# A change to a kernel

A Trainium2 kernel in Tile for eight cores. Each change is traced through the code before it is run; then its result is given, and at the end why.

## The inputs

From the reference program:

~~~python
D_MODEL = 1024
BATCH = 1
SEQ = 256
DEPTH = 4
GRID_W = 64
CTX_LEN = 256
N_MIXERS = 3
N_HEADS = 16
HEAD_DIM = D_MODEL // N_HEADS
WIN_H = 8
WIN_W = 16
CONV_W = 3
POOL_WINDOWS = (2, 4, 8, 16)
N_POOL_GROUPS = len(POOL_WINDOWS)
POOL_GC = D_MODEL // N_POOL_GROUPS
D_FF = ((8 * D_MODEL // 3 + 255) // 256) * 256
N_MOD = 6
EPS = 1e-6
N_LAYERS_A = (DEPTH + 2) // 3
N_LAYERS_B = (DEPTH + 1) // 3
N_LAYERS_C = DEPTH // 3
kernel_name = "hybrid_natten_shortconv_pool_dit"
_drawn_inputs = setup_float32
def setup_float32(seed: int = 0) -> dict:
    key = jax.random.key(0)
    ks = jax.random.split(key, 20)
    D, F = D_MODEL, D_FF
    f32 = jnp.float32
    def nrm(k, shape, s):
        return jax.random.normal(k, shape, f32) * s
    return {
        "x": nrm(ks[0], (BATCH, SEQ, D), 1.0),
        "c": nrm(ks[1], (BATCH, D), 1.0),
        "ctx": nrm(ks[2], (BATCH, CTX_LEN, D), 1.0),
        "c_ctx": nrm(ks[3], (D,), 1.0),
        "adaln_w": nrm(ks[4], (DEPTH, D, N_MOD * D), 0.5 * D ** -0.5),
        "adaln_b": nrm(ks[5], (DEPTH, N_MOD * D), 0.02),
        "norm_mix_g": 1.0 + nrm(ks[6], (DEPTH, D), 0.05),
        "norm_ffn_g": 1.0 + nrm(ks[7], (DEPTH, D), 0.05),
        "ffn_w1": nrm(ks[8], (DEPTH, D, F), D ** -0.5),
        "ffn_w3": nrm(ks[9], (DEPTH, D, F), D ** -0.5),
        "ffn_w2": nrm(ks[10], (DEPTH, F, D), F ** -0.5),
        "na_w_qkv": nrm(ks[11], (N_LAYERS_A, D, 3 * D), D ** -0.5),
        "na_w_o": nrm(ks[12], (N_LAYERS_A, D, D), D ** -0.5),
        "na_rpb": nrm(ks[13], (N_LAYERS_A, N_HEADS, 2 * WIN_H - 1, 2 * WIN_W - 1), 0.2),
        "sc_w_in": nrm(ks[14], (N_LAYERS_B, D, 3 * D), D ** -0.5),
        "sc_conv_w": nrm(ks[15], (N_LAYERS_B, CONV_W, D), CONV_W ** -0.5),
        "sc_w_out": nrm(ks[16], (N_LAYERS_B, D, D), D ** -0.5),
        "pool_w": nrm(ks[17], (N_LAYERS_C, N_POOL_GROUPS, POOL_GC, POOL_GC), POOL_GC ** -0.5),
        "pool_scale": 1.0 + nrm(ks[18], (N_LAYERS_C, D), 0.1),
        "final_g": 1.0 + nrm(ks[19], (D,), 0.05),
    }
def setup_float32(seed=0):
    import zlib
    import numpy as np
    out = dict(_drawn_inputs(seed))
    spreads = {}
    factors = {'na_rpb': 8.0}
    for name, (base, spread) in spreads.items():
        noise = np.random.default_rng([zlib.crc32(name.encode()), seed]).standard_normal(out[name].shape)
        drawn = base * np.exp(spread * noise) if base else spread * noise
        out[name] = __import__('jax').numpy.asarray(drawn.astype(out[name].dtype))
    for name, factor in factors.items():
        out[name] = (out[name] * factor).astype(out[name].dtype)
    return out
def setup_inputs():
    return {k: jnp.asarray(v).astype(jnp.bfloat16) for k, v in setup_float32(0).items()}
~~~

## The kernel

This version passes the check below. Parts that the changes do not touch are left out, as marked.

~~~python
from concourse import mybir
import concourse.bass as bass
BF = mybir.dt.bfloat16
F32 = mybir.dt.float32
AL = mybir.AluOpType
AF = mybir.ActivationFunctionType
AX = mybir.AxisListType
GROUP = [list(range(8))]
S8 = ("core_a", "core_b", "hbm")
EPS = 1e-6
RS2 = (16 / 5) ** 2
T = 256
WINDOW = 5
NB = {"x": 2, "c": 2, "x0": 1, "x1": 1}
def home(s, t):
    return (s, t) if len(s) == 1 else ("x", int(s[1]))
def si_of(s):
    return 0 if s[0] == "x" else 1
def shifts(t):
    return 2 if t == 0 else 0
# ... lines 21 to 40 left out
def chain(a, b):
    yield from a
    return (yield from b)
def both(*gens):
    out, live = [None] * len(gens), list(enumerate(gens))
    while live:
        for i, g in list(live):
            try:
                next(g)
            except StopIteration as e:
                out[i] = e.value
                live.remove((i, g))
                continue
            yield
    return out
class K:
    def __init__(self, tc, ins, outs, pools):
        self.tc, self.nc, self.ins, self.outs = tc, tc.nc, ins, outs
        self.cst, self.wt, self.ex, self.ac, self.ps = pools
        self.n = 0
        self.cc, self.sems, self.wq, self.open = {}, {}, [], None
    def psum(self, shape, tag, dtype=F32):
        self.n += 1
        return self.ps.tile(shape, dtype, name=f"{tag}_{self.n}", tag=tag, bufs={"mm": 4, "big": 2, "msc": 2}[tag])
    def act(self, shape, tag, dtype=F32, bufs=None):
        self.n += 1
        kw = {} if bufs is None else {"bufs": bufs}
        return self.ac.tile(shape, dtype, name=f"{tag}_{self.n}", tag=tag, **kw)
    def raw(self, t):
        return t[:].bitcast(mybir.dt.int32)
    def chan(self, stream, outs, ring=None):
        self.shut(True)
        outs = list(outs)
        block = self.tc.collective(replica_groups=GROUP, shared_outs=[t[:] for t in outs], sems=ring or len(outs), stream=stream)
        cc = block.__enter__()
        self.open = stream, block, cc, outs
        self.cc[stream] = cc
        self.sems[stream] = list(cc.sems)[-len(outs):]
    def shut(self, wait):
        if self.open:
            _, block, cc, outs = self.open
            if wait:
                cc.wait_entry_barrier(synchronizes=[t[:] for t in outs])
            block.__exit__(None, None, None)
            self.open = None
    def exch(self, out, src, pattern, kind, stream):
        self.send(self.cc[stream], out, src, pattern, kind, stream)
        if self.open and self.open[0] == stream:
            self.shut(False)
    def send(self, cc, out, src, pattern, kind, stream):
        r = self.sems[stream].pop(0)
        inc = cc.remote_dma_broadcast_einops(self.raw(out), self.raw(src), remote_sem=r, **{kind: pattern})
        cc.wait_inc(r, inc, acquire=[out[:]])
    def gbuf(self, kind, s, t):
        self.n += 1
        w = 128 if kind in ("Go", "Z") else 130 + shifts(t)
        hs, ht = home(s, t)
        tag = "G2" if kind == "Gf" else kind
        return self.ex.tile([128, 8, w], BF, name=f"{kind}{s}_{self.n}", tag=f"{tag}{ht}_{hs}", bufs=2 if tag in ("Gm", "G2") else 1)
    def wdma(self, out, in_):
# ... lines 101 to 104 left out
        self.wq.append(i)
    def setup(self):
        nc, ins, cst = self.nc, self.ins, self.cst
# ... lines 108 to 110 left out
        self.adw = {}
        cT = cst.tile([128, 2], BF, name="cT")
        self.xl = {s: cst.tile([128, 2, 128], BF, name=f"xl_{s}") for s in "cx"}
# ... lines 114 to 123 left out
        self.W["qkv0"] = self.load_cols("wqkv0", ins["na_w_qkv"][0], 4, (1,))
# ... lines 125 to 131 left out
        self.W["qkv0"].update(self.load_cols("wqkv0", ins["na_w_qkv"][0], 4, (0, 2)))
# ... lines 133 to 139 left out
        idb = cst.tile([128, 128], BF, name="idb")
        nc.vector.tensor_copy(idb[:], idf[:])
# ... lines 142 to 145 left out
        self.idf, self.idb, self.ones = idf, idb, ones
        th = cst.tile([128, 2], F32, name="cth")
        nc.scalar.activation(th[:], cT[:], AF.Tanh, scale=0.5)
        hc = cst.tile([128, 2], F32, name="chalf")
        nc.vector.tensor_scalar(hc[:], cT[:], 0.5, None, AL.mult)
        sc = cst.tile([128, 2], BF, name="silu_c")
        nc.vector.scalar_tensor_tensor(sc[:], th[:], 1.0, hc[:], AL.add, AL.mult)
# ... lines 153 to 157 left out
    def residual_in(self, s):
        nc = self.nc
        pt = self.psum([128, 2, 128], "msc", BF)
        for t in range(2):
            nc.tensor.transpose(pt[:, t, :], self.xl[s][:, t, :], self.idb[:])
        yield
        for t in range(2):
            xt = self.act([128, 128], f"xT{t}_{s}", bufs=3)
            nc.vector.tensor_copy(xt[:], pt[:, t, :])
            self.xT[s, t] = xt[:]
            yield
    def vectors(self, V, n):
        nc, cst = self.nc, self.cst
        vps = self.psum([128, n], "msc", BF)
        nc.tensor.transpose(vps[:], V[:, :], self.idb[0:n, 0:n])
# ... lines 173 to 176 left out
    def vec2(self):
# ... lines 178 to 180 left out
        for i in range(3):
            self.nc.vector.tensor_scalar(self.taps[:, i, :], self.idb[:], self.VT2[:, 5 + i:6 + i], None, AL.mult)
        yield
    def load_adaln(self, l, a, b):
        d = self.adw.setdefault(l, {})
        for j in range(a, b):
            d[j] = self.wt.tile([128, 1024], BF, name=f"adw{l}_{j}", tag="adw", bufs=8)
# ... lines 188 to 190 left out
    def adaln(self, l, j0, j1):
        nc, n, adw = self.nc, (j1 - j0) * 2, self.adw[l]
        ps = self.psum([128, 8, n], "msc")
        for c in range(8):
            for j in range(j0, j1):
                nc.tensor.matmul(ps[:, c, (j - j0) * 2:(j - j0) * 2 + 2], lhsT=adw[j][:, c * 128:(c + 1) * 128],
                                 rhs=self.sc[:], start=True, stop=True)
        yield
        snd = self.ex.tile([128, 8, n], F32, name=f"mods{l}_{j0}")
        nc.vector.tensor_copy(snd[:], ps[:])
        rcv = self.modr[(l, j0)]
        self.exch(rcv, snd, "R p S f -> S p R f", "rearrange", "m")
# ... lines 203 to 206 left out
    def adaln_recv(self, l, j0, j1):
        nc, rcv, M = self.nc, self.modr[(l, j0)], self.M[l]
        nc.vector.tensor_reduce(M[:, j0:j1, :].rearrange("p j s -> p (j s)"), rcv[:].rearrange("p r n -> p n r"), axis=AX.X, op=AL.add)
        yield
        for s in range(2):
            nc.vector.tensor_tensor(M[:, j0:j1, s], M[:, j0:j1, s], self.VT[:, 4 + l * 6 + j0:4 + l * 6 + j1], AL.add)
        yield
        A = self.A[l]
        for jj in (1, 4):
            if j0 <= jj < j1:
                g = self.VT if jj == 1 else self.VT2
                nc.vector.tensor_scalar(A[:, jj, :], M[:, jj, :], 1.0, g[:, l:l + 1], AL.add, AL.mult)
        if j0 <= 5 < j1:
            nc.vector.tensor_scalar(A[:, 5, :], M[:, 5, :], 0.5, None, AL.mult)
        if l == 2 and j0 <= 2 < j1:
            nc.vector.tensor_scalar(A[:, 2, :], M[:, 2, :], self.VT2[:, 8:9], None, AL.mult)
# ... lines 223 to 247 left out
    def load_ffn(self, l):
        nc = self.nc
        w1 = self.wt.tile([128, 8, 352], BF, name=f"w1_{l}", tag="w1", bufs=2)
        w3 = self.wt.tile([128, 8, 352], BF, name=f"w3_{l}", tag="w3", bufs=2)
        w2 = self.wt.tile([128, 3, 1024], BF, name=f"w2_{l}", tag="w2", bufs=2)
        for h in range(4):
            for w, nm in ((w1, "ffn_w1"), (w3, "ffn_w3")):
                self.wdma(w[:, 2 * h:2 * h + 2, :], self.ins[nm][l, 256 * h:256 * h + 256].rearrange("(k p) c -> p k c", p=128))
        for k in range(3):
            m = 128 if k < 2 else 96
            for h in range(2):
                self.wdma(w2[0:m, k, 512 * h:512 * h + 512], self.ins["ffn_w2"][l, 128 * k:128 * k + m, 512 * h:512 * h + 512])
        return w1, w3, w2
    def bias_consts(self):
# ... lines 262 to 264 left out
        for half, dr0 in ((0, 5), (1, 4)):
            src = bass.AP(tensor=h[:, :, :, :].tensor, offset=dr0 * 31 - 48, ap=[[1, 64], [465, 4], [1, 219]])
            self.wdma(raw[half * 64:(half + 1) * 64], src)
        self.mask = mask = self.cst.tile([128, 64], BF, name="wmask")
        nc.gpsimd.memset(mask[:], 0.0)
        for half in range(2):
            m = mask[half * 64:(half + 1) * 64]
# ... lines 272 to 277 left out
        for half in range(2):
            fs = flip[:, half * 64:(half + 1) * 64]
            nc.gpsimd.affine_select(out=fs, in_=fs, compare_op=AL.not_equal, fill=1.0, base=-63 - 64 * half,
# ... lines 281 to 283 left out
    def biases(self):
        for lh in range(4):
            r = self.raw_b[:, lh, :]
            win = bass.AP(tensor=r.tensor, offset=r.offset, ap=[list(r.ap[0]), [31, 6], [1, 64]])
            self.nc.vector.tensor_tensor(self.B[:, lh], win, self.mask[:].unsqueeze(1).to_broadcast([128, 6, 64]), AL.add)
            yield
            if lh == 1:
                yield from self.pool_matrix()
    def pool_consts(self):
        nc, cst = self.nc, self.cst
        self.df = cst.tile([128, 2, T], F32, name="pm_d")
        nc.gpsimd.iota(self.df[:], pattern=[[-128, 2], [1, T]], base=0, channel_multiplier=-1, allow_small_or_imprecise_dtypes=True)
        self.ed = cst.tile([128, 2, 8], F32, name="pm_e")
        for i, (b, st) in enumerate(((0, 1), (8, -1))):
            nc.gpsimd.iota(self.ed[:, i, :], pattern=[[st, 8]], base=b, channel_multiplier=0, allow_small_or_imprecise_dtypes=True)
    def pool_scalars(self):
        nc, cst = self.nc, self.cst
        vp = nc.vector.partition_id()
        self.grp = vp // 2
        tab = cst.tile([128, 4, 4], F32, name="pm_tab")
        for w in range(4):
            h = float(1 << w)
            for i, v in enumerate((h, 1 - h, 2 * h, 0.5 / h)):
                nc.gpsimd.memset(tab[:, w, i:i + 1], v)
        self.tab = tab
    def pool_matrix(self):
        nc, cst = self.nc, self.cst
        self.pm_h = h = cst.tile([128, 4], F32, name="pm_h")
        nc.vector.tensor_copy(h[:].unsqueeze(1), self.tab[:, bass.ds(self.grp, 1), :])
        self.PM = cst.tile([128, 2, T], BF, name="PM")
        cnt = cst.tile([128, 2, 8], F32, name="pm_c")
        self.pm_i = inv = cst.tile([128, T], F32, name="pm_i")
        nc.vector.tensor_scalar(cnt[:], self.ed[:], h[:, 0:1], h[:, 2:3], AL.add, AL.min)
        nc.vector.tensor_copy(inv[:, 8:T - 8], h[:, 3:4].to_broadcast([128, T - 16]))
        nc.vector.reciprocal(inv[:, 0:8], cnt[:, 0, :])
        nc.vector.reciprocal(inv[:, T - 8:T], cnt[:, 1, :])
        yield
        for t in range(2):
            yield from self.pool_rows(t)
    def pool_rows(self, t):
        nc, h, inv = self.nc, self.pm_h, self.pm_i
        a = self.act([128, T], "pm_a", bufs=1)
        b = self.act([128, T], "pm_b", bufs=1)
        nc.vector.scalar_tensor_tensor(a[:], self.df[:, t, :], h[:, 0:1], inv[:], AL.is_le, AL.mult)
        yield
        nc.vector.scalar_tensor_tensor(b[:], self.df[:, t, :], h[:, 1:2], a[:], AL.is_ge, AL.mult)
        yield
        d, e = t * 128, (1 - t) * 128
# ... lines 332 to 346 stand in the diff
        nc.scalar.activation(sq[:], xT, AF.Square)
        yield
        if scale is not None:
            nc.vector.tensor_scalar(P[:, 0:128], xT, scale, None, AL.mult)
            yield
        return sq
    def norm_send(self, kind, s, t, P, sq):
        nc = self.nc
        pss = self.psum([128, 1], "msc")
        nc.tensor.matmul(pss[:], lhsT=sq[:], rhs=self.ones[:], start=True, stop=True)
        yield
        c = 128 + shifts(t)
        nc.vector.tensor_scalar(P[:, c:c + 2].bitcast(F32), pss[:], RS2 / 1024, RS2 * EPS / 8, AL.mult, AL.add)
        G = self.dst[s, kind].pop(0)
        self.exch(G, P, "R p f -> S p R f", "repeat", s)
        yield
        return G
    def rs_col(self, G):
        nc, I32 = self.nc, mybir.dt.int32
        nt = len(G)
        m = self.act([128, nt], "rs_m", bufs=4)
        for t, g in enumerate(G):
            c = 128 + shifts(t)
            nc.vector.tensor_reduce(m[:, t:t + 1], g[:, :, c:c + 2].bitcast(F32).rearrange("p r t -> p t r"), axis=AX.X, op=AL.add)
            yield
        yi = self.act([128, nt], "rs_y", I32, bufs=4)
        nc.vector.tensor_scalar(yi[:], m[:].bitcast(I32), -0.5, float(0x5F3759DF), AL.mult, AL.add)
        yield
        y = yi[:].bitcast(F32)
        q = self.act([128, nt], "rs_q", bufs=4)
        nc.vector.tensor_tensor(q[:], y, y, AL.mult)
        yield
        v = self.act([128, nt], "rs_v", bufs=4)
        nc.vector.scalar_tensor_tensor(v[:], q[:], -1.0, m[:], AL.mult, AL.mult)
        yield
        p = self.act([128, nt], "rs_p", bufs=4)
        nc.vector.scalar_tensor_tensor(p[:], v[:], 4.2, v[:], AL.add, AL.mult)
        yield
        p2 = self.act([128, nt], "rs_p2", bufs=4)
        nc.vector.scalar_tensor_tensor(p2[:], p[:], 7.0, v[:], AL.add, AL.mult)
        yield
        rs = self.act([128, nt], "rs", bufs=6)
        nc.vector.scalar_tensor_tensor(rs[:], p2[:], 7.0, y, AL.add, AL.mult)
        yield
        return rs
    def rs_row(self, rs):
        nc, nt = self.nc, rs.shape[1]
        rp = self.psum([128, nt, 128], "msc")
        for t in range(nt):
            nc.tensor.matmul(rp[:, t, :], lhsT=rs[:, t:t + 1].to_broadcast([128, 128]), rhs=self.idf[:], start=True, stop=True)
        yield
        R = self.act([128, nt, 128], "R", bufs=4)
        nc.scalar.copy(R[:], rp[:])
        yield
        return R
    def proj(self, G, w_of, M=128):
        nc = self.nc
        ps = self.psum([128, len(G), 130], "mm")
        for t, g in enumerate(G):
            n = 128 + shifts(t)
            for k in range(8):
                nc.tensor.matmul(ps[0:M, t, 0:n], lhsT=w_of(k), rhs=g[:, k, 0:n], start=(k == 0), stop=(k == 7))
            yield
        return ps
    def tok(self, ps, M=128):
        return ps[0:M, :, 0:128]
    def shift(self, ps, s, M=128, scale=None):
        c = 128 + si_of(s)
        b = self.act([128, 1], "b", bufs=12)
        if scale is None:
            self.nc.scalar.copy(b[0:M, :], ps[0:M, 0, c:c + 1])
        else:
            self.nc.scalar.activation(b[0:M, :], ps[0:M, 0, c:c + 1], AF.Copy, scale=scale)
        return b
    def qk(self, ps, R, s, nm):
        nc = self.nc
        f = 0.125 if nm == "q" else 1.0
        t = self.act([128, 2, 128], "qk_t", bufs=3)
        nc.vector.tensor_tensor(t[:], self.tok(ps), R[:], AL.mult)
        yield
        b = self.shift(ps, s, scale=f)
        o = self.act([128, T], f"{nm}_{s}", BF, bufs=1)
        nc.scalar.activation(o[:], t[:].rearrange("p a b -> p (a b)"), AF.Identity, bias=b[:], scale=f)
        yield
        return o
# ... lines 432 to 437 stand in the diff
        R = yield from self.rs_row(rs)
        for nm in ps:
            d[nm] = yield from self.qk(ps[nm], R, s, nm)
        pv = self.psum([128, 3, 128], "mm")
        for t in (2, 0, 1):
            for k in range(8):
                lhs = G[t][:, k, 0:128] if t < 2 else G[0][:, k, c:c + 1].to_broadcast([128, 128])
                nc.tensor.matmul(pv[:, t, :], lhsT=lhs, rhs=w[2][:, k, :], start=(k == 0), stop=(k == 7))
            yield
        vb = self.act([128, 128], "vb", bufs=2)
        nc.scalar.copy(vb[:], pv[:, 2, :])
        yield
        d["v"] = v = self.act([128, 2, 128], f"v_{s}", BF, bufs=1)
# ... lines 451 to 460 stand in the diff
                hs = slice(h * 64, (h + 1) * 64)
                key = (h, t) if nb == 2 else h
                if key not in tiles:
                    tiles[key] = self.psum([128, 2, T], "mm")
                S = tiles[key]
                for j, kv in enumerate(kvs):
                    b = lbias is not None and j == 0
                    slot = S[:, j if nb == 2 else t, :]
                    nc.tensor.matmul(slot, lhsT=q[hs, t * 128:(t + 1) * 128], rhs=kv["k"][hs, :], start=True, stop=not b)
                    if b:
                        d0 = 2 - 2 * t
# ... lines 472 to 480 stand in the diff
        nc.vector.tensor_reduce(nm[:], S, axis=AX.X, op=AL.max, negate=True)
        yield
        P = self.act([128, W], "P", BF, bufs=4)
        sm = self.act([128, 1], "psumr", bufs=4)
        nc.scalar.activation(P[:], S, AF.Exp, bias=nm[:], accum_out=sm[:])
        yield
        r = self.act([128, 1], "rcp", bufs=4)
        nc.vector.reciprocal(r[:], sm[:])
        yield
        Pn = self.act([128, W], "Pn", BF, bufs=4)
# ... lines 491 to 530 stand in the diff
    def residual(self, ps, gate, s, t):
        hs, ht = home(s, t)
        xn = self.act([128, 128], f"xT{ht}_{hs}", bufs=3)
        self.nc.vector.scalar_tensor_tensor(xn[:], ps, gate, self.xT[s, t], AL.mult, AL.add)
        self.xT[s, t] = xn[:]
    def ffn(self, l, s, G):
        nc, nb = self.nc, NB[s]
        w1, w3, w2 = self.W[f"f{l}"]
        rows = (128, 128, 96)
        own = s if nb == 2 else "xc"[int(s[1])]
        a = [self.act([128, nb, 128], f"a{i}_{own}", BF, bufs=1) for i in range(3)]
        wide = [128, nb, 128]
        def gate_a(i, p1, p3):
            m = rows[i]
            t1 = self.act(wide, f"t1_{own}", bufs=2)
            nc.vector.tensor_tensor(t1[0:m], self.tok(p1, m), R[0:m], AL.mult)
            yield
            t3 = self.act(wide, f"t3_{own}", bufs=2)
            nc.vector.tensor_tensor(t3[0:m], self.tok(p3, m), R[0:m], AL.mult)
            yield
            b1, hb = self.shift(p1, s, m), self.shift(p1, s, m, 0.5)
            h1 = self.act(wide, f"h1_{own}", BF, bufs=2)
            nc.scalar.activation(h1[0:m], t1[0:m], AF.Identity, bias=b1[0:m])
            yield
            th = self.act(wide, f"th_{own}", bufs=2)
            nc.scalar.activation(th[0:m], t1[0:m], AF.Tanh, bias=hb[0:m], scale=0.5)
            yield
            b3 = self.shift(p3, s, m)
            h3 = self.act(wide, f"h3_{own}", BF, bufs=2)
            nc.scalar.activation(h3[0:m], t3[0:m], AF.Identity, bias=b3[0:m])
            yield
            return h1, h3, th
        def gate_b(i, h1, h3, th):
            m = rows[i]
            g = self.act(wide, f"g_{own}", BF, bufs=2)
            nc.vector.tensor_tensor(g[0:m], h1[0:m], h3[0:m], AL.mult)
            yield
            nc.vector.scalar_tensor_tensor(a[i][0:m], th[0:m], 1.0, g[0:m], AL.add, AL.mult)
            yield
        def half(i, j):
# ... lines 571 to 576 stand in the diff
        R = R[:]
        ga = yield from gate_a(0, p, q)
        p = yield from half(1, 0)
        q = yield from half(1, 1)
        gb = yield from gate_a(1, p, q)
        yield from gate_b(0, *ga)
        p = yield from half(2, 0)
# ... lines 584 to 627 stand in the diff
        wide = [128, 2, 128]
        tcv = self.act(wide, f"t1_{s}", bufs=2)
        nc.vector.tensor_tensor(tcv[:], self.tok(pc), R[:], AL.mult)
        yield
        tv = self.act(wide, f"t3_{s}", bufs=2)
        nc.vector.tensor_tensor(tv[:], self.tok(pv), R[:], AL.mult)
        yield
        bc, bv = self.shift(pc, s), self.shift(pv, s)
        gc = self.act(wide, f"h1_{s}", BF, bufs=2)
        nc.scalar.activation(gc[:], tcv[:], AF.Identity, bias=bc[:])
        yield
        cv = self.act([128, T + 2], "cv", BF, bufs=2)
        nc.vector.memset(cv[:, 0:1], 0.0)
        nc.vector.memset(cv[:, T + 1:T + 2], 0.0)
        flat = "p a b -> p (a b)"
        nc.vector.scalar_tensor_tensor(cv[:, 1:T + 1], tv[:].rearrange(flat), bv[:], gc[:].rearrange(flat), AL.add, AL.mult)
        yield
        pb = yield from self.proj(G, lambda k: win[0][:, k, :])
        tb = self.act(wide, f"th_{s}", bufs=2)
        nc.vector.tensor_tensor(tb[:], self.tok(pb), R[:], AL.mult)
        yield
# ... lines 649 to 663 stand in the diff
        for t in range(2):
            us.append(self.act([128, 2, 128], f"usel{t}", BF, bufs=2))
            nc.vector.tensor_copy(us[t][:], G[t][:, bass.ds(self.grp * 2, 2), 0:128])
            yield
        rs = yield from self.rs_col(G)
        pz = self.psum([128, 2, 128], "msc")
        for t in range(2):
            for k in range(2):
                nc.tensor.matmul(pz[:, t, :], lhsT=us[t][:, k, :], rhs=self.W["pw"][:, k, :], start=(k == 0), stop=(k == 1))
            yield
        z = []
        for t in range(2):
# ... lines 676 to 686 stand in the diff
        P = self.ex.tile([128, 132], BF, name=f"Pf{s}", tag=f"P{ht}_{hs}", bufs=2)
        nc.vector.memset(P[:, 128:130], 0.0)
        yield
        yield from self.ffn_sum(3, s, t)
        sq = yield from self.norm_a(s, t, P, None)
        u = self.act([128, 128], "uf", BF, bufs=2)
        nc.vector.tensor_scalar(u[:], self.xT[s, t], self.VT2[:, 4:5], None, AL.mult)
        yield
        pt = self.psum([128, 128], "big", BF)
        nc.tensor.transpose(pt[:], u[:], self.idb[:])
        yield
        nc.vector.tensor_copy(P[:, 0:128], pt[:])
        yield
        G = yield from self.norm_send("Gf0", s, t, P, sq)
        rs = yield from self.rs_col([G])
        O = self.ex.tile([128, 8, 128], BF, name=f"O{t}{s}", tag=f"Y{ht}_c", bufs=1)
        nc.vector.tensor_scalar(O[:, 0:6], G[:, 0:6, 0:128], rs[:], None, AL.mult)
        yield
        nc.scalar.activation(O[:, 6:8], G[:, 6:8, 0:128], AF.Copy, scale=rs[:])
        nc.sync.dma_start(out=self.outs[0][0, ht * 128:(ht + 1) * 128, :], in_=O[:].rearrange("p r f -> p (r f)"))
        yield
    def phase(self, i, s):
        kinds = (("Gm",), ("Go", "G2", "Z", "Gm"), ("Go", "G2", "Z", "Gm", "G2"), ("Z", "Gm"), ("Go",), ("G2", "Z", "Gf"))[i]
        outs = []
        for k in kinds:
            for t in range(NB[s]):
                G = self.gbuf(k, s, t)
                self.dst.setdefault((s, f"{k}{t}"), []).append(G)
# ... lines 715 to 777 stand in the diff
        yield
        self.load1f()
        yield
        self.load2()
        yield
        self.load3()
        yield
    def warm(self, n):
        ps = self.psum([128, 512], "msc")
        for _ in range(n):
# ... lines 788 to 794 stand in the diff
            for _ in range(n):
                next(self.gen[name])
    def load1(self):
        self.load_adaln(1, 0, 6)
        self.W["win"] = self.load_cols("win", self.ins["sc_w_in"][0], 4, (1, 2, 0))
        self.W["o1"] = self.load_o("wout", self.ins["sc_w_out"][0])
    def load1f(self):
        self.W["f1"] = self.load_ffn(1)
    def load2(self):
        self.load_adaln(2, 0, 6)
        self.W["pw"] = self.cst.tile([128, 2, 128], BF, name="pw")
        self.wdma(self.W["pw"][:], self.ins["pool_w"][0, 0].rearrange("(k p) c -> p k c", p=128))
        self.W["f2"] = self.load_ffn(2)
    def load3(self):
        self.load_adaln(3, 0, 6)
        self.W["qkv3"] = self.load_cols("wqkv1", self.ins["na_w_qkv"][1], 4, (1, 2, 0))
        self.W["o3"] = self.load_o("wo1", self.ins["na_w_o"][1])
# ... lines 812 to 818 stand in the diff
                     for k, n in (((0, 0), 2), ((0, 2), 4), ((1, 0), 6), ((2, 0), 6), ((3, 0), 6))}
        self.chan("m", self.modr.values(), ring=72)
        self.setup()
        self.load_adaln(0, 2, 6)
# ... lines 823 to 841 stand in the diff
def kernel(tc, ins, outs):
    with tc.sbuf_pool(name="cst", bufs=1) as cst, tc.sbuf_pool(name="wt", bufs=1) as wt, \
            tc.sbuf_pool(name="ex", bufs=1) as ex, tc.sbuf_pool(name="ac", bufs=2) as ac, \
            tc.psum_pool(name="ps", bufs=1) as ps:
        E = mybir.EngineType
        with tc.manual_schedule(engines={E.PE, E.Activation, E.DVE, E.Pool}):
            K(tc, ins, outs, (cst, wt, ex, ac, ps)).run()
~~~

## The check

Each version is built for the chip and then run in the instruction-level simulator with its race detector on. The run must end, and the outputs must be finite and agree with the reference within bounds. A version can fail by a data race, a semaphore race, a deadlock, NaN or inf, wrong values, a read of memory that it has not written, or a refusal by the build. The simulator fills memory that was never written with NaN and refuses most reads of bytes that still belong to an earlier tile. Tile gives a tile its slot at its first write; tiles of one tag take their slots in the order in which the code first writes them, while other ready work may be reordered; a deadlock over slots is found when the kernel is built.

## Change 1, to the kernel above

~~~diff
--- before.py
+++ after.py
@@ -332,15 +332,13 @@
         nc.vector.tensor_tensor(self.PM[:, t, d:d + 128], b[:, d:d + 128], self.idf[:], AL.subtract)
         nc.vector.tensor_copy(self.PM[:, t, e:e + 128], b[:, e:e + 128])
         yield
-    def norm_prep(self, l, half, s):
-        out = []
-        for t in range(NB[s]):
-            hs, ht = home(s, t)
-            P = self.ex.tile([128, 130 + shifts(t)], BF, name=f"P{l}{half}{s}{t}", tag=f"P{ht}_{hs}", bufs=2)
-            if shifts(t):
-                self.nc.vector.tensor_copy(P[:, 128:130], self.M[l][:, 3 * half, :])
-            out.append(P)
-        return out
+    def norm_prep(self, l, half, s, t):
+        hs, ht = home(s, t)
+        P = self.ex.tile([128, 130 + shifts(t)], BF, name=f"P{l}{half}{s}{t}", tag=f"P{ht}_{hs}", bufs=2)
+        if shifts(t):
+            self.nc.vector.tensor_copy(P[:, 128:130], self.M[l][:, 3 * half, :])
+        yield
+        return P
     def norm_a(self, s, t, P, scale):
         nc, xT = self.nc, self.xT[s, t]
         sq = self.act([128, 128], "xsq", BF, bufs=4)
@@ -432,6 +430,8 @@
     def qkv(self, l, s, G, d):
         nc, c, w = self.nc, 128 + si_of(s), self.W[f"qkv{l}"]
         ps = {"k": (yield from self.proj(G, lambda k: w[1][:, k, :]))}
+        if "q" in d:
+            yield from self.phase(4 if l else 1, s)
         rs = yield from self.rs_col(G)
         if "q" in d:
             ps["q"] = yield from self.proj(G, lambda k: w[0][:, k, :])
@@ -451,10 +451,9 @@
         for t in range(2):
             nc.vector.scalar_tensor_tensor(v[:, t, :], pv[:, t, :], rs[:, t:t + 1], vb[:], AL.mult, AL.add)
             yield
-    def scores(self, q, kvs, lbias):
+    def scores(self, q, kvs, lbias, out):
         nc = self.nc
         nb = len(kvs)
-        out = {}
         tiles = {}
         for t in range(2):
             for h in range(2):
@@ -472,9 +471,9 @@
                         nc.tensor.matmul(slot, lhsT=self.flip[:], rhs=self.B[:, lbias * 2 + h, d0:d0 + 4, :].rearrange("p a b -> p (a b)"), start=False, stop=True)
                 out[h, t] = S[:] if nb == 2 else S[:, t, :]
                 yield
-        return out
     def softmax(self, S, W):
         nc = self.nc
+        S = S()
         if W == 512:
             S = S.rearrange("p a b -> p (a b)")
         nm = self.act([128, 1], "nmax", bufs=4)
@@ -491,40 +490,38 @@
         nc.vector.tensor_scalar(Pn[:], P[:], r[:], None, AL.mult)
         yield
         return Pn
-    def attend(self, s, l, kvs, lbias):
+    def attend(self, s, l, kvs, t):
         nc = self.nc
         nk = 2 * len(kvs)
-        S = yield from self.scores(kvs[0]["q"], kvs, lbias)
-        self.Go[s] = []
-        for t in range(2):
-            Pn = yield from both(*(self.softmax(S[h, t], nk * 128) for h in range(2)))
-            PT = []
-            for h in range(2):
-                tp = self.psum([128, nk, 128], "big", BF)
-                for k in range(nk):
-                    nc.tensor.transpose(tp[:, k, :], Pn[h][:, k * 128:(k + 1) * 128], self.idb[:])
-                yield
-                PT.append(self.act([128, nk, 128], f"PT{h}", BF, bufs=2))
-                (nc.scalar.copy if t == 0 or h == 0 else nc.vector.tensor_copy)(PT[h][:], tp[:])
-                yield
-            po = self.psum([128, 128], "msc")
-            for h in range(2):
-                hs = slice(h * 64, (h + 1) * 64)
-                for k in range(nk):
-                    nc.tensor.matmul(po[hs, :], lhsT=kvs[k // 2]["v"][:, k % 2, hs], rhs=PT[h][:, k, :], start=(k == 0), stop=(k == nk - 1))
-            yield
-            o = self.ex.tile([128, 128], BF, name=f"o{l}_{s}{t}", tag=f"o{t}_{s}", bufs=2)
-            nc.vector.tensor_copy(o[:], po[:])
-            self.o_send(o, s, t)
-            yield
+        S = self.S[s, l]
+        Pn = yield from both(*(self.softmax(lambda h=h: S[h, t], nk * 128) for h in range(2)))
+        PT = []
+        for h in range(2):
+            tp = self.psum([128, nk, 128], "big", BF)
+            for k in range(nk):
+                nc.tensor.transpose(tp[:, k, :], Pn[h][:, k * 128:(k + 1) * 128], self.idb[:])
+            yield
+            PT.append(self.act([128, nk, 128], f"PT{h}", BF, bufs=2))
+            (nc.scalar.copy if h == 0 or nk == 4 and t == 0 else nc.vector.tensor_copy)(PT[h][:], tp[:])
+            yield
+        po = self.psum([128, 128], "msc")
+        for h in range(2):
+            hs = slice(h * 64, (h + 1) * 64)
+            for k in range(nk):
+                nc.tensor.matmul(po[hs, :], lhsT=kvs[k // 2]["v"][:, k % 2, hs], rhs=PT[h][:, k, :], start=(k == 0), stop=(k == nk - 1))
+        yield
+        o = self.ex.tile([128, 128], BF, name=f"o{l}_{s}{t}", tag=f"o{t}_{s}", bufs=2)
+        nc.vector.tensor_copy(o[:], po[:])
+        self.o_send(o, s, t)
+        yield
     def o_send(self, o, s, t):
         G = self.dst[s, f"Go{t}"].pop(0)
-        self.Go[s].append(G)
+        self.Go[s, t] = G
         self.exch(G, o, "R p f -> S p R f", "repeat", s)
     def out_proj(self, w, gate, s, t):
         ps = self.psum([128, 128], "msc")
         for k in range(8):
-            self.nc.tensor.matmul(ps[:], lhsT=w[:, k, :], rhs=self.Go[s][t][:, k, :], start=(k == 0), stop=(k == 7))
+            self.nc.tensor.matmul(ps[:], lhsT=w[:, k, :], rhs=self.Go[s, t][:, k, :], start=(k == 0), stop=(k == 7))
         yield
         self.residual(ps[:], gate, s, t)
         yield
@@ -571,6 +568,8 @@
             m, w = rows[i], (w1, w3)[j]
             return self.proj(G, lambda k: w[:, k, i * 128:i * 128 + m], m)
         p = yield from half(0, 0)
+        if l == 2:
+            yield from self.phase(3, s)
         rs = yield from self.rs_col(G)
         q = yield from half(0, 1)
         R = yield from self.rs_row(rs)
@@ -584,44 +583,46 @@
         q = yield from half(2, 1)
         yield from gate_b(1, *gb)
         ga = yield from gate_a(2, p, q)
-        banks = [[self.psum([128, 4, 128], tag) for tag in ("big", "mm")] for _ in range(nb)]
-        def down(t, b, kts):
-            for o in range(4):
-                mt = b * 4 + o
-                for kt in kts:
-                    m = rows[kt]
-                    nc.tensor.matmul(banks[t][b][:, o, :], lhsT=w2[0:m, kt, mt * 128:(mt + 1) * 128], rhs=a[kt][0:m, t, :],
-                                     start=(kt == 0 and o == 0), stop=(kt == 2 and o == 3))
+        self.down[s] = [[self.psum([128, 4, 128], tag) for tag in ("big", "mm")] for _ in range(nb)], a, w2
         for t in range(nb):
             for b in range(2):
-                down(t, b, (0, 1))
+                self.down_part(s, t, b, (0, 1))
                 yield
         yield from gate_b(2, *ga)
-        self.Z[s] = []
-        for t in range(nb):
-            hs, ht = home(s, t)
-            Y = self.ex.tile([128, 8, 128], BF, name=f"Y{l}{s}{t}", tag=f"Y{ht}_{hs}", bufs=1)
-            for b in range(2):
-                down(t, b, (2,))
+    def down_part(self, s, t, b, kts):
+        banks, a, w2 = self.down[s]
+        for o in range(4):
+            mt = b * 4 + o
+            for kt in kts:
+                m = (128, 128, 96)[kt]
+                self.nc.tensor.matmul(banks[t][b][:, o, :], lhsT=w2[0:m, kt, mt * 128:(mt + 1) * 128], rhs=a[kt][0:m, t, :],
+                                      start=(kt == 0 and o == 0), stop=(kt == 2 and o == 3))
+    def ffn_send(self, l, s, t):
+        nc = self.nc
+        hs, ht = home(s, t)
+        Y = self.ex.tile([128, 8, 128], BF, name=f"Y{l}{s}{t}", tag=f"Y{ht}_{hs}", bufs=1)
+        for b in range(2):
+            self.down_part(s, t, b, (2,))
+            yield
+            (nc.scalar.copy, nc.vector.tensor_copy)[b](Y[:, 4 * b:4 * b + 4, :], self.down[s][0][t][b][:])
+            if b == 0:
                 yield
-                (nc.scalar.copy, nc.vector.tensor_copy)[b](Y[:, 4 * b:4 * b + 4, :], banks[t][b][:])
-                if b == 0:
-                    yield
-            Z = self.dst[s, f"Z{t}"].pop(0)
-            self.exch(Z, Y, "R p S f -> S p R f", "rearrange", s)
-            self.Z[s].append(Z)
-            yield
+        Z = self.dst[s, f"Z{t}"].pop(0)
+        self.exch(Z, Y, "R p S f -> S p R f", "rearrange", s)
+        self.Z[s, t] = Z
+        yield
     def ffn_sum(self, l, s, t):
         nc, si = self.nc, si_of(s)
         ps = self.psum([128, 128], "msc")
         for k in range(8):
-            nc.tensor.matmul(ps[:], lhsT=self.idb[:], rhs=self.Z[s][t][:, k, :], start=(k == 0), stop=(k == 7))
+            nc.tensor.matmul(ps[:], lhsT=self.idb[:], rhs=self.Z[s, t][:, k, :], start=(k == 0), stop=(k == 7))
         yield
         self.residual(ps[:], self.A[l][:, 5, si:si + 1], s, t)
         yield
     def conv(self, G, s, win):
         nc = self.nc
         pc = yield from self.proj(G, lambda k: win[1][:, k, :])
+        yield from self.phase(2, s)
         rs = yield from self.rs_col(G)
         pv = yield from self.proj(G, lambda k: win[2][:, k, :])
         R = yield from self.rs_row(rs)
@@ -649,15 +650,16 @@
         bb = self.shift(pb, s)
         yield
         pt = self.psum([128, T], "msc")
+        self.cv[s] = tb, bb, pt
         for i in range(3):
             nc.tensor.matmul(pt[:], lhsT=self.taps[:, i, :], rhs=cv[:, i:i + T], start=(i == 0), stop=(i == 2))
         yield
-        self.Go[s] = []
-        for t in range(2):
-            o = self.ex.tile([128, 128], BF, name=f"oc_{s}{t}", tag=f"o{t}_{s}", bufs=2)
-            nc.vector.scalar_tensor_tensor(o[:], tb[:, t, :], bb[:], pt[:, t * 128:(t + 1) * 128], AL.add, AL.mult)
-            self.o_send(o, s, t)
-            yield
+    def conv_out(self, s, t):
+        tb, bb, pt = self.cv[s]
+        o = self.ex.tile([128, 128], BF, name=f"oc_{s}{t}", tag=f"o{t}_{s}", bufs=2)
+        self.nc.vector.scalar_tensor_tensor(o[:], tb[:, t, :], bb[:], pt[:, t * 128:(t + 1) * 128], AL.add, AL.mult)
+        self.o_send(o, s, t)
+        yield
     def poolmix(self, G, s):
         nc, si = self.nc, si_of(s)
         us = []
@@ -676,11 +678,10 @@
             z.append(self.act([128, 128], f"z{t}", BF, bufs=2))
             nc.scalar.activation(z[t][:], pz[:, t, :], AF.Copy, scale=rs[:, t:t + 1])
             yield
-        ps = self.psum([128, T], "msc")
+        self.pooled[s] = ps = self.psum([128, T], "msc")
         for t in range(2):
             nc.tensor.matmul(ps[:], lhsT=z[t][:], rhs=self.PM[:, t, :], start=(t == 0), stop=(t == 1))
         yield
-        return ps
     def final(self, s, t):
         nc = self.nc
         hs, ht = home(s, t)
@@ -715,63 +716,66 @@
                 outs.append(G)
         self.chan(s, outs)
         yield
-    def norm(self, kind, s, P, scale, before):
-        G = []
-        sq = yield from both(*(chain(before(t), self.norm_a(s, t, P[t], scale)) for t in range(NB[s])))
-        for t in range(NB[s]):
-            G.append((yield from self.norm_send(f"{kind}{t}", s, t, P[t], sq[t])))
-        return G
+    def norm(self, kind, l, s, t, P, scale, before):
+        yield from before
+        sq = yield from self.norm_a(s, t, P, scale)
+        self.G[s, kind, l][t] = yield from self.norm_send(f"{kind}{t}", s, t, P, sq)
     def stream(self, s):
-        si = si_of(s)
         yield from self.phase(0, s)
         yield from self.residual_in(s)
         for l in range(4):
-            last = l == 3
-            M, A = self.M[l], self.A[l]
             yield f"L{l}"
-            P = self.norm_prep(l, 0, s)
-            yield
-            before = (lambda t: self.ffn_sum(l - 1, s, t)) if l else (lambda t: iter(()))
-            G = yield from self.norm("Gm", s, P, A[:, 1, si:si + 1], before)
+            G = self.G[s, "Gm", l]
             if l in (0, 3):
-                kv = self.kv.setdefault(l, {})
-                d = kv.setdefault(s, {})
-                if not (last and s == "c"):
-                    yield from self.phase(4 if last else 1, s)
+                d = self.kv[l, s]
+                if l == 0 or s == "x":
                     d["q"] = None
                 yield from self.qkv(l, s, G, d)
-                if last and s == "c":
-                    return
-                yield from self.attend(s, l, [d, kv["c"]] if s == "x" else [d], l // 3 if s == "x" else None)
-                if last:
+                if l == 0 or s == "x":
+                    yield from self.scores(d["q"], self.kvs(l, s), l // 3 if s == "x" else None, self.S[s, l])
+                if l:
                     return
             elif l == 1:
-                yield from self.phase(2, s)
                 yield from self.conv(G, s, self.W["win"])
+            else:
+                yield from self.poolmix(G, s)
             yield f"O{l}"
-            P = self.norm_prep(l, 1, s)
-            yield
-            if l == 2:
-                ps = yield from self.poolmix(G, s)
-                def before(t):
-                    self.residual(ps[:, t * 128:(t + 1) * 128], A[:, 2, si:si + 1], s, t)
-                    yield
-            else:
-                before = lambda t: self.out_proj(self.W[f"o{l}"], M[:, 2, si:si + 1], s, t)
-            G = yield from self.norm("G2", s, P, A[:, 4, si:si + 1], before)
-            if l == 2:
-                yield from self.phase(3, s)
-            yield from self.ffn(l, s, G)
-    def block(self, t):
-        s = f"x{t}"
+            yield from self.ffn(l, s, self.G[s, "G2", l])
+    def kvs(self, l, s):
+        return [self.kv[l, "x"], self.kv[l, "c"]] if s == "x" else [self.kv[l, "c"]]
+    def pool_out(self, s, t):
+        self.residual(self.pooled[s][:, t * 128:(t + 1) * 128], self.A[2][:, 2, si_of(s):si_of(s) + 1], s, t)
+        yield
+    def block(self, s, t):
+        si = si_of(s)
+        for l in range(4):
+            M, A = self.M[l], self.A[l]
+            P = yield from self.norm_prep(l, 0, s, t)
+            yield from self.norm("Gm", l, s, t, P, A[:, 1, si:si + 1], self.ffn_sum(l - 1, s, t) if l else ())
+            yield f"g{l}"
+            if l == 3 and s == "c":
+                return
+            if l in (0, 3):
+                yield from self.attend(s, l, self.kvs(l, s), t)
+            elif l == 1:
+                yield from self.conv_out(s, t)
+            if l == 3:
+                break
+            P = yield from self.norm_prep(l, 1, s, t)
+            before = self.pool_out(s, t) if l == 2 else self.out_proj(self.W[f"o{l}"], M[:, 2, si:si + 1], s, t)
+            yield from self.norm("G2", l, s, t, P, A[:, 4, si:si + 1], before)
+            yield f"o{l}"
+            yield from self.ffn_send(l, s, t)
+        yield from self.tail(f"x{t}", t)
+    def tail(self, s, t):
         M, A = self.M[3], self.A[3]
         yield from self.phase(5, s)
-        P = self.norm_prep(3, 1, s)
-        yield
+        P = yield from self.norm_prep(3, 1, s, 0)
         self.xT[s, 0] = self.xT["x", t]
-        self.Go[s] = [self.Go["x"][t]]
-        G = yield from self.norm("G2", s, P, A[:, 4, 0:1], lambda _: self.out_proj(self.W["o3"], M[:, 2, 0:1], s, 0))
-        yield from self.ffn(3, s, G)
+        self.Go[s, 0] = self.Go["x", t]
+        yield from self.norm("G2", 3, s, 0, P, A[:, 4, 0:1], self.out_proj(self.W["o3"], M[:, 2, 0:1], s, 0))
+        yield from self.ffn(3, s, self.G[s, "G2", 3])
+        yield from self.ffn_send(3, s, 0)
         yield from self.final(s, 0)
     def loads(self):
         self.load1()
@@ -788,7 +792,7 @@
             self.nc.tensor.matmul(ps[:], lhsT=self.idb[:], rhs=self.hotw[:], start=True, stop=True)
     def ordered(self, text):
         for tok in text.split():
-            name, n = tok[:-len(tok.lstrip("abclwxyz"))], int(tok.lstrip("abclwxyz"))
+            name, n = tok[:-len(tok.lstrip("abcdelwxyz"))], int(tok.lstrip("abcdelwxyz"))
             if name == "w":
                 self.warm(n)
                 continue
@@ -812,7 +816,10 @@
         self.W["f3"] = self.load_ffn(3)
     def run(self):
         nc, cst, ins = self.nc, self.cst, self.ins
-        self.dst, self.W, self.kv, self.Go, self.Z = {}, {}, {}, {}, {}
+        self.dst, self.W, self.Go, self.Z, self.cv, self.pooled, self.down = {}, {}, {}, {}, {}, {}, {}
+        self.G = {(s, k, l): [None] * NB[s] for s in NB for k in ("Gm", "G2") for l in range(4)}
+        self.kv = {(l, s): {} for l in (0, 3) for s in "cx"}
+        self.S = {(s, l): {} for s in "cx" for l in (0, 3)}
         self.M = [cst.tile([128, 6, 2], F32, name=f"M{l}") for l in range(4)]
         self.A = [cst.tile([128, 6, 2], F32, name=f"A{l}") for l in range(4)]
         self.modr = {k: self.ex.tile([128, 8, n * 2], F32, name=f"modr{k[0]}_{k[1]}")
@@ -823,19 +830,11 @@
         self.bias_consts()
         self.W["o0"] = self.load_o("wo0", ins["na_w_o"][0])
         self.W["f0"] = self.load_ffn(0)
-        self.gen = {"c": self.stream("c"), "x": self.stream("x"), "y": self.block(0), "z": self.block(1),
+        self.gen = {"c": self.stream("c"), "x": self.stream("x"), "d": self.block("c", 0), "e": self.block("c", 1), "y": self.block("x", 0), "z": self.block("x", 1),
                     "a": self.adalns(), "b": self.biases(), "l": self.loads()}
         self.ordered("""
-            c1 a2 c1 x1 w1 c2 a2 c1 w4 a2 c3 a1 c3 x1 a1 c1 x1 w1 x1 c1 a1 x2 c1 a1 c1 x1 c2 x4 c4 x1 c2 x1 c5 x1 c2 x1 c4 a1 c2 x1 c1 x6 c2 b1 c3 x1
-            c1 w1 c1 w1 c2 b1 x1 a1 l2 b1 c1 a1 x2 c2 x1 c1 x2 c2 b1 c1 b1 x1 b1 c4 x1 c1 a1 c1 b1 x1 c1 b1 c1 w2 x1 c1 b1 c1 x1 c2 a2 w1 x1 b1 x1 w1
-            x1 c4 x2 b1 w2 c2 x1 c1 x2 c1 x4 c4 x2 w1 x2 c2 x1 w2 x1 c1 x1 c4 x2 c1 x3 a1 c4 x2 c1 x1 c1 x1 c2 x1 c4 a1 x5 c1 a1 x2 c2 x1 c3 x1 a1 c3
-            a1 c5 x1 c2 x2 c2 x1 c3 x1 c2 x1 c1 x1 c1 x4 c4 x2 c6 x1 a2 c1 x7 c1 x1 c2 x2 c2 x1 c3 x3 c1 x8 c1 x6 c4 x1 c1 x1 c1 x2 c2 x3 c2 x1 c1 x4
-            c1 x5 c4 x1 c1 x1 c2 x2 c2 x3 c1 x1 l1 c2 x3 c1 x1 c1 x1 c3 x1 c1 x3 c1 x3 c1 x1 c1 x2 c1 x1 c3 a1 x4 a1 x1 c3 x2 c1 x3 c5 x1 a1 c2 x2 c3
-            x7 c10 x1 c1 x1 c1 x2 c1 x1 c11 x2 c2 x1 c1 x2 c5 x1 c1 x5 c4 x1 c2 x2 c6 x1 c2 x1 c1 x2 c1 x6 c5 x1 c1 x2 c1 x4 a1 x1 c1 x6 c1 a1 x4 c1
-            x1 c4 x3 c1 x2 c1 x3 c3 x3 c1 x2 c2 x6 a1 c4 x1 c6 x3 c2 x2 l1 c2 a1 c1 x1 a1 c4 x2 c4 w1 c1 x1 c1 x1 c1 x4 c1 x1 c4 x2 c2 x3 c4 x3 c5 x1
-            c1 x1 c3 x1 c2 x1 c1 x2 c1 x2 c1 x1 c1 x4 c2 a1 c4 x3 c1 x1 c2 x2 c1 x3 c1 x2 c2 x1 c6 x3 c1 x1 c1 x1 c2 x7 c1 x1 c1 x1 c1 x1 c1 x1 c1 x7
-            c1 a1 x2 c1 x2 a1 c1 x2 c1 x2 c1 x8 c2 x5 c5 x3 c2 x2 c1 x5 c1 x2 c6 w1 c2 x1 c1 x1 y2 x1 z2 x2 w1 x5 c1 x4 c6 a1 c1 x11 c1 x16 w7 c1 x29
-            y28 z15 w2 y1 z1 y2 z7 y1 z1 y1 z4 y2 z1 w2 z4 y3 z1 y1 z1 y1 z1 y1 z2 y2 z2 y4 z5 y1 z1 y1 z1 y1 z1 y2 z1 w2 y5 z8 y8 z7 y1 z2
+            a8 b11 c5 x5 d6 e6 c30 y6 z6 x30 a9 l1 a6 l1 d22 e22 c48 y22 z22 x48 l1 a6 d12 e12 c25 y12 z12 x25 d9 e9 c48 y9 z9 x48 l1 a6 d12 e12 c16
+            y12 z12 x16 d7 e7 c49 y7 z7 x49 d12 e12 c20 y12 z12 x29 y82 z82
         """)
         for g in self.gen.values():
             assert next(g, 0) == 0
~~~

### Trace

1. The diff, hunk by hunk.
 - `norm_prep`: becomes a generator for one `t`; pool tag `P{ht}_{hs}`, bufs 2.
 - `qkv`: opens phase 1 or 4 after the k projection.
 - `scores`: fills a dictionary `out`; `softmax` takes a callable. PSUM tag `mm`.
 - `attend`: one `t` per call, driven by `block`; tags `big`, `msc`, `PT{h}`.
 - `o_send`, `out_proj`: `self.Go` is keyed `(s, t)`.
 - `ffn`: the final `kt=2` matmuls, Y and the send move to `down_part` and `ffn_send`; the banks stay in `self.down[s]`. Tags `big`, `mm`.
 - `conv`, `poolmix`: their results stay in PSUM (`msc`) through `self.cv` and `self.pooled`.
 - `stream`, `block`, `tail`, `run`: new generators d and e, and a new coarse order.

2. Do the token counts fit the generators? `c5` is phase (1), `residual_in` (3), `L0` (1). `d6` is `norm_prep` 1, `norm_a` 2, `norm_send` 2, `g0` 1. `c30` is k 2, phase 1, `rs_col` 8, q 2, `rs_row` 2, two `qk` 4, pv 3, vb 1, v 2, `scores` 4, `O0` 1, which makes 30. `d12` is `ffn_send` 4, `norm_prep` 1, `ffn_sum` 2, norm 4, `g1` 1. `c48` is the FFN's 47 plus `L1`. The counts fit the stage boundaries, so each token ends where a stage ends and no premature `StopIteration` is visible here.

3. Are the channel receive buffers created before use? Phase 0 (`c5`) makes Gm for `d6 e6`. Phase 1 falls inside `c30`, after both Gm sends have popped their semaphores, and makes Go, G2, Z, Gm for `d22 e22` and `d12 e12`. Phase 2 falls inside `c25`, after `d12 e12` used Gm. It makes two G2 entries for layers 1 and 2, and phase 3 is inside the layer-2 FFN, after `d7 e7`. The lists match.

4. Are the dictionary reads written first? `self.S[s, l]` is filled by `scores` in `c30` before `d22`; `self.G[..][t]` is set by `norm` before the stream reads it; `self.down[s]` is set in `c48` before `d12`; `self.kv[0, "c"]` has k and v from `c30` before `x30` reads its k. The lambda binds `h` by default argument, and `t` is constant within `attend`. No name is read early.

5. Lifetime of `mm` (4 slots) in the first layer. For c, `nb` is 1, so `key = h` and `scores` writes two tiles; each holds both `t` in `S[:, t, :]`. Their last readers are the softmax of `t=0` in `d22` and of `t=1` in `e22`. The order is `c30 y6 z6 x30 a9 l1 a6 l1 d22 e22`. Within `x30`, k and q take two slots beside c's two; pv follows when k or q has been consumed by `qk`. Then `scores` for x has `nb == 2`, so `key = (h, t)` makes four `mm` tiles. Live demand is 2 + 4 = 6 against 4.

6. Can the third x score tile get a slot? After k, q and pv are released, x's first two score tiles take the two slots not held by c. The third needs one of c's tiles, released only when both `d22` and `e22` have read it. x's own four tiles are read only in `y22` and `z22`, later still. So the matmul for the third tile must wait for the softmax of `e22`.

7. Does the DVE and ACT work reach `e22` without the Tensor engine? The kernel runs under `tc.manual_schedule(engines={E.PE, E.Activation, E.DVE, E.Pool})`, which names exactly these engines; `ordered` steps the generators in the text's order. With the emitted order kept on each, PE stands at x's third score matmul. Behind it lie the adaLN matmuls of the `a` tokens and the transposes `nc.tensor.transpose(tp[:, k, :], Pn[h]...)` of `d22`. On DVE, the `t=1` reduction of `e22` comes after d's `nc.vector.tensor_copy` of `tp` for `h=1`: with `nk = 2` the condition `h == 0 or nk == 4 and t == 0` is false for `h = 1`. That copy waits for the transpose, which waits behind the blocked matmul. The cycle is: PE x score, slot release, DVE reduction in `e22`, DVE copy in `d22`, PE transpose, PE x score.

8. Could another order on PE dissolve that? Tags fix only first writes within `mm`, and d's transposes go to `big`, so a scheduler free to pull them ahead could free c's tiles. The manual schedule over PE and DVE speaks against that freedom, though its implementation is not printed. The Trainium skill's TensorE page also states that matmuls start and complete in program order, with only LDWEIGHTS pulled ahead, so hardware gives no escape once the queue is emitted.

9. The `big` tag, 2 slots. `c48` writes `self.down["c"]`: two `big` and two `mm` banks, each awaiting `down_part(s, t, b, (2,))`. These come in `d12 e12`, after `y22 z22 x48 l1 a6`. But `y22` needs `tp = self.psum([128, nk, 128], "big", BF)` with both `big` slots held. PE would stop at y's transpose before ever reaching d's closing `down_part`. This is a second independent cycle. In the earlier code the closing matmuls and copies followed in the same generator, and c and x were interleaved finely.

10. The `msc` tag, 2 slots. `c25` leaves c's conv result `pt` live until `d9 e9`, and `x25` leaves x's until `y9 z9`. Both slots are then held when `d9` runs `out_proj`, which needs `msc`. c's tile is released by `conv_out` of e in `e9`, which follows d's `out_proj` and its DVE residual. This is a third cycle of the same form.

11. Is there any earlier fault? SBUF `P`, `o` and `Y` are written and sent in the same pairs as before. PSUM sizes are unchanged: 4 + 2 + 2 tiles of one bank fill the eight banks, so no slack slot exists. Data order is covered by tile tracking, and nothing printed breaks the numbers.

12. Weighing. The naming, channel and step counts close. The slots do not: results that used to be consumed inside one generator now wait in PSUM across whole stages of the other stream, with 6 tiles wanted of 4 in `mm`, no free `big` at `y22`, and no free `msc` at `d9`. The first met is `mm` at x's layer-0 scores, found while building. The only doubt is whether the scheduler may reorder PE work under the manual schedule. The forecast is a deadlock over slots.

Verdict before the run: it deadlocks (chance of passing: 7 in 100).

### Result

The version deadlocked.

~~~text
concourse.bass_interp.DeadlockException: Deadlock detected!
Tile adw1_4_682 (needed by I-683, InstDMACopy from kernel.py::101) is waiting for a slot of tag 'adw' of pool 'wt' (bufs=8); all of that tag's slots are held by adw0_2_207, adw0_3_210, adw0_4_213, adw0_5_216, adw1_0_670, adw1_1_673, adw1_2_676, adw1_3_679.
Tile mm_86_612 (needed by I-613, InstMatmult from kernel.py::468) is waiting for a slot of tag 'mm' of pool 'ps' (bufs=4); all of that tag's slots are held by mm_50_472, mm_51_474, mm_84_604, mm_85_608.
If the tiles on a line above must be live at the same time, raise bufs= for their tag or give some of them another tag.
Core 0, ins I-614, InstMatmult from kernel.py::471 deadlocked waiting for instruction I-613, InstMatmult from kernel.py::468 to start in instruction I-614
Core 0, ins I-615, InstMatmult from kernel.py::468 deadlocked waiting for instruction I-614, InstMatmult from kernel.py::471 to start in instruction I-615
Core 0, ins I-617, InstMatmult from kernel.py::468 deadlocked waiting for instruction I-613, InstMatmult from kernel.py::468 to start in instruction I-617
Core 0, ins I-617, InstMatmult from kernel.py::468 deadlocked waiting for instruction I-615, InstMatmult from kernel.py::468 to start in instruction I-617
Core 0, ins I-618, InstMatmult from kernel.py::471 deadlocked waiting for instruction I-613, InstMatmult from kernel.py::468 to start in instruction I-618
Core 0, ins I-619, InstMatmult from kernel.py::468 deadlocked waiting for instruction I-618, InstMatmult from kernel.py::471 to start in instruction I-619
Core 0, ins I-621, InstMatmult from kernel.py::172 deadlocked waiting for instruction I-619, InstMatmult from kernel.py::468 to start in instruction I-621
Core 0, ins I-623, InstTensorCopy from kernel.py::175 deadlocked waiting for instruction I-621, InstMatmult from kernels/tile_ow
~~~

## Trying a fix

Steps 5 to 7 found it: `mm_86_612` at I-613 is the third x score tile, refused beside `mm_50_472`, `mm_51_474`, `mm_84_604`, `mm_85_608`. Blocked PE also strands the `adw` readers. The order text must consume PSUM results before the other stream allocates, as steps 9 and 10 require too.

~~~diff
--- before.py
+++ after.py
@@ -834,6 +834,8 @@
                     "a": self.adalns(), "b": self.biases(), "l": self.loads()}
         self.ordered("""
-            a8 b11 c5 x5 d6 e6 c30 y6 z6 x30 a9 l1 a6 l1 d22 e22 c48 y22 z22 x48 l1 a6 d12 e12 c25 y12 z12 x25 d9 e9 c48 y9 z9 x48 l1 a6 d12 e12 c16
-            y12 z12 x16 d7 e7 c49 y7 z7 x49 d12 e12 c20 y12 z12 x29 y82 z82
+            c1 a8 b11 c4 x5 d6 e6 c30 y6 z6 a9 l1 a6 l1 d14 e14 d8 e8 x30 y14 z14 y8 z8
+            c48 d4 e4 d8 e8 x48 y4 z4 y8 z8 l1 a6 c25 d1 e1 d8 e8 x25 y1 z1 y8 z8
+            c48 d4 e4 d8 e8 x48 y4 z4 y8 z8 l1 a6 c16 d7 e7 x16 y7 z7
+            c49 d4 e4 d8 e8 x49 y4 z4 y8 z8 c20 x29 y14 z14 y68 z68
         """)
         for g in self.gen.values():
~~~

Every held PSUM result is now read before another stream allocates: four x scores meet an empty `mm`, both `big` banks drain before a transpose, and one `msc` result leaves one slot. Token totals are unchanged. Splits 14+8, 4+8 and 1+8 send both blocks' tiles in the earlier kind order. The risk is a semaphore race or a collective fault that the deadlock hid, since no run has yet passed the build. Chance of passing: 66 in 100.

The patched version passed the check.

The pass confirms that the new order removes the slot cycle; it was not run on a chip. The patch cures the fault and gives up placing `x30` before `d22`. Only the whole order was tested, so the `big` and `msc` parts, the split tokens and the `c1` moved ahead of `a8`, which has no part in the reported wait, are unproven alone. "Every held PSUM result is now read before another stream allocates" is false: `y6 z6` take `msc` tiles while c's scores hold `mm`; it holds per contended tag.

## Why change 1 failed

A slot frees only when its readers have run, and PE kept the code's order, as the message's chain shows. So the PE work that those readers wait for, directly or through their own engine's order, must stand ahead of the allocation that needs their slot. In the passing kernel `attend` called `scores` and read its tiles in the same generator, finely interleaved with the other stream, and the down matmuls and their copies likewise closed inside `ffn`; that protected these lines.

On a chip. The build stops while the instructions are being ordered, so no program exists and nothing reaches a chip.

The trace in hindsight. The forecast was right, by the right cause. Steps 5 and 6 decided it and hold; so do the counts of `c30`, `d22` and `c48`.

Step 7's cycle through d's copy of `tp` is valid, but the message shows DVE stopped earlier, at I-623, likely in the `a9` work. The printed message breaks off there, so the rest of the cycle, from I-623 over the later DVE work to the softmax reads that free c's tiles, is inferred from the code. The `adw` wait was not foreseen; it is likely a consequence of the stopped PE. Step 8 left open whether PE work could be reordered. The message's edges from I-615 to I-617, the next score tile, and from I-619 to I-621, a transpose outside `scores`, settle that PE kept the code's order there.

Step 9 is wrong that PE would stop at y's transpose: had `x30` got through, x's four score tiles would hold all of `mm` until `y22 z22`, and PE would stop at the first projection of the earlier `c48`. The cycles of steps 9 and 10 were never shown alone. The patched version has neither: `d4 e4` follows each `c48` before x's next transposes, and `c25 d1 e1` stands before `x25`.

To carry over. When a generator is split so that PSUM results wait across stages run in a hand-written order, count per tag the tiles live at each token, and check that the readers that free them are queued before the next stage that needs their slots.
